# A change to a kernel

A Trainium2 kernel in raw Bass. Each change is traced through the code before it is run; then its result is given, and at the end why.

## The inputs

From the reference program:

~~~python
D_MODEL = 1024
BATCH = 1
SEQ = 512
DEPTH = 1
N_META = 16
ATT_HEADS = 4
ATT_HEAD_DIM = 64
ATT_V_DIM = 2 * ATT_HEAD_DIM
REC_HEADS = 4
REC_DK = 128
REC_DV = 128
ATT_WIDTH = ATT_HEADS * ATT_V_DIM
REC_WIDTH = REC_HEADS * REC_DV
MIX_WIDTH = ATT_WIDTH + REC_WIDTH
COL_SIZES = (
    ATT_HEADS * 2 * ATT_HEAD_DIM,
    ATT_HEADS * 2 * ATT_HEAD_DIM,
    ATT_WIDTH,
    REC_HEADS * REC_DK,
    REC_HEADS * REC_DK,
    REC_WIDTH,
    REC_WIDTH,
)
IN_COLS = sum(COL_SIZES)
SPLIT_POINTS = tuple(int(v) for v in np.cumsum(COL_SIZES)[:-1])
Q_BLOCK = 128
REC_CHUNK = 64
ROPE_THETA = 10000.0
PEER_HEADS = 8
PEER_QUERY_DIM = 256
N_KEYS = 128
N_EXPERTS = N_KEYS * N_KEYS
PEER_TOPK = 16
PEER_BLOCK = 128
EPS = 1e-6
DEPTH_2 = 4
N_MIXERS = 3
EXPAND = 2
D_INNER = EXPAND * D_MODEL
POOL_WINDOWS = (2, 4, 8, 16)
N_POOL_GROUPS = len(POOL_WINDOWS)
POOL_GROUP = D_INNER // N_POOL_GROUPS
CONV_WIDTH = 3
N_HEADS = 16
QK_NOPE_DIM = 128
QK_ROPE_DIM = 64
Q_LORA_RANK = 384
def setup_inputs(seed=0):
    out = dict(first_inputs(seed))
    for name, value in second_inputs(seed + 1).items():
        if name != "x":
            out[name + "_2"] = value
    return out
def setup_inputs(seed=0):
    import zlib
    import numpy as np
    out = dict(_drawn_inputs(seed))
    spreads = {}
    factors = {'diff_lambda_k2': 4.173,
     'pool_norm_2': 2.777,
     'pool_scale_2': 3.941,
     'conv_norm_2': 2.79,
     'mla_norm_2': 8.0,
     'mla_q_norm_2': 8.0,
     'mla_kv_norm_2': 8.0,
     'final_norm_2': 2.795}
    for name, (base, spread) in spreads.items():
        noise = np.random.default_rng([zlib.crc32(name.encode()), seed]).standard_normal(out[name].shape)
        drawn = base * np.exp(spread * noise) if base else spread * noise
        out[name] = __import__('jax').numpy.asarray(drawn.astype(out[name].dtype))
    for name, factor in factors.items():
        out[name] = (out[name] * factor).astype(out[name].dtype)
    return out
~~~

## The kernel

This version passes the check below. Parts that the changes do not touch are left out, as marked.

~~~python
import math
from contextlib import ExitStack
import numpy as np
import concourse.bass as bass
from concourse import mybir
F32 = mybir.dt.float32
F32R = mybir.dt.float32r
BF16 = mybir.dt.bfloat16
PARTS = 3
BATCH = 8
I32 = mybir.dt.int32
U32 = mybir.dt.uint32
# ... lines 13 to 15 left out
P = 128
D = 1024
KD = D // P
T = 512
TT = T // P
M = 16
TM = T + M
TH = T // 2
EPS = 1e-6
# ... lines 25 to 33 left out
KI = DI // P
WINDOWS = (2, 4, 8, 16)
MLA_HEADS = 16
QL, KL = 3, 2
MLA_SCALE = (128 + 64) ** -0.5
COLUMNS = 53200
STAGE = 64
# ... lines 41 to 44 left out
RING = 4
SLAB = 8 * P
# ... lines 47 to 56 left out
SLAB_AT, N_FIRST = _starts(_FIRST, 0)
# ... lines 58 to 68 left out
        for slab in range(start, start + size):
# ... lines 70 to 77 left out
TILE_AT, N_TILES = _starts(
    (("ak", 4), ("aq", 4), ("rf", 4), ("av", 5), ("rq", 4), ("ri", 5), ("rg", 4), ("wo", 8), ("wq", 16), ("sk", 16),
     ("hid", KEYS), ("pin0", 32), ("pgrp0", 16), ("pout0", 8), ("cin", 64), ("cout", 8),
     ("mlat", 6), ("mz", 16), ("mqr", 8), ("mhead", 48), ("mout", 8),
     ("pin1", 32), ("pgrp1", 16), ("pout1", 8)), 0)
# ... lines 83 to 99 left out
def _weight_places(tile):
# ... lines 101 to 103 left out
    first = (QL + KL) * i + (QL if x == "k" else 0)
    return [("w", w // 8, w % 8) for w in range(first, first + (QL if x == "q" else KL))]
def _head_slabs():
    order, last = [], {}
# ... lines 108 to 116 left out
    out, step = {}, 0
    for x in range(RING, len(HEAD_SLABS) + RING):
        step = max(step + 1 if x > RING else 0, step_of.get(HEAD_SLAB_LAST[x - RING], -1) + 1)
# ... lines 120 to 127 left out
    for step, products in at_step.items():
# ... lines 129 to 132 left out
OUT_ORDER, OUT_AT_STEP = _out_order()
# ... lines 134 to 137 left out
        s0, t0 = SLAB_AT[name], TILE_AT[name]
# ... lines 139 to 167 left out
NORMS = (("mix", 8), ("ffn", 8), ("fin1", 0), ("pool0", 8), ("conv", 8), ("mla", 8), ("qlat", 3), ("kvlat", 2), ("pool1", 8), ("fin2", 8))
NORM_I = {name: i for i, (name, _) in enumerate(NORMS)}
NORM_K = dict(NORMS)
NORM_AT, _ = _starts(NORMS, 0)
STREAMED = ("ffn", "pool0", "conv", "mla", "pool1", "fin2")
AHEAD_OF_NORM = ("mix", "ffn", "pool0", "conv", "mla", "pool1")
RAW_AT, _ = _starts([(name, KD) for name in AHEAD_OF_NORM], 0)
RAW_TILES = dict(mix=4, ffn=6, pool0=4, conv=4, mla=6, pool1=4)
SCALED_AT, _ = _starts([(name, RAW_TILES[name]) for name in AHEAD_OF_NORM], 0)
FIRST_OF = dict(mix="ak", ffn="wq", pool0="pin0", conv="cin", mla="mlat", pool1="pin1")
SPLIT_AT, _ = _starts([(name, n) for name, n in NORMS if name in ("mix", "ffn", "pool0", "conv", "mla", "qlat", "kvlat", "pool1")], 0)
# ... lines 179 to 186 left out
def product(pe, out, w, x, start, stop):
    pe.matmul(out, w[1], x[0], start=start, stop=False)
    pe.matmul(out, w[0], x[1], start=False, stop=False)
    return pe.matmul(out, w[0], x[0], start=False, stop=stop)
# ... lines 191 to 197 left out
    def wait(self, n=None):
        self.eng.wait_ge(self.sem, at(self.n if n is None else n, self.i, self.per))
# ... lines 200 to 205 left out
def build(nc, a):
    with ExitStack() as ctx:
        psA = ctx.enter_context(nc.psum_tensor("ring_banks", [P, 4, 512], F32))
        psB = ctx.enter_context(nc.psum_tensor("work_banks", [P, 4, 512], F32))
# ... lines 210 to 225 left out
        def sem(name):
            return ctx.enter_context(nc.semaphore(name))
        hT = region("hT", KD, T)
        xn = region("xn", KD, T)
        spare = region("spare", KD * T)
        xx = rounded("xx", "xn", 2 * KD, T)
# ... lines 232 to 238 left out
        sq = region("sq", 2, TM)
# ... lines 240 to 242 left out
        newt = region("newt", TM)
        token_ms, token_root = [region(f"token_{x}", 2, TT) for x in ("mean", "root")]
        token_rstd = region("token_factor", 2, TT)
        ones = region("ones", P)
        const = region("const", N_CONST)
        par = region("par", N_PAR)
        ident = const[:, 0:P]
# ... lines 250 to 252 left out
        def pcol(name, i=0, n=1):
            c = PAR_AT[name] + i
            return par[:, c:c + n]
# ... lines 256 to 355 left out
        zb_lo = rounded("zb_lo", "zb", KI, T)
# ... lines 357 to 389 left out
        def raw_parts(name, *columns):
            parts = [nc.alloc_sbuf_tensor_at(f"raw_{name}{i}", [P, n, T], F32R, offset=base + 4 * column)[:]
# ... lines 392 to 404 left out
        raw_x = dict(
# ... lines 406 to 408 left out
            conv=raw_parts("conv", (place["y_lo"], KD), (place["y_hi"], KD)),
# ... lines 410 to 437 left out
        z_h = sem("gated_split")
# ... lines 439 to 441 left out
        done = sem("tile_computed")
        out_ = sem("tile_taken")
        sqr = sem("square_ready")
        squ = sem("square_summed")
        tot = sem("streamed_squares_summed")
        n_f = sem("token_factor_ready")
        n_sp = sem("token_factor_spread")
        msr = sem("mean_square_ready")
        roots_in = sem("root_table_in")
        rtr = sem("root_ready")
        xnr = sem("normed_ready")
# ... lines 453 to 530 left out
        s_out = sem("output_written")
        block = ctx.enter_context(nc.Block())
        def slab(s):
            return whi[s % RING], wlo[s % RING]
# ... lines 535 to 540 left out
        def pick(parts, *index):
            return tuple(p[(slice(None),) + index] for p in parts)
        def slab_n(s):
            return s + 1 - 2 * (s > SLAB_AT["sk"])
        def slab_in(eng, s, i=None, per=RING):
            eng.wait_ge(split_v_ if s in VECTOR_SLABS else split, at(LOW_N[s], i, per))
        @block.sync
        def _(sp):
            def load_slab(src, s, j, i=None):
                if s >= RING:
                    step = 0 if i is None else FREED[s] - FREED[s - RING]
                    sp.wait_ge(done, at(FREED[s - RING], i, step))
                piece = src[j] if i is None else src[bass.ds(i * RING + j, 1)].rearrange("o p n -> p (o n)")
                sp.dma_start(slot[s % RING], piece.rearrange("p (k m) -> p k m", k=8)).then_inc(loaded[s % RING], 16)
            def layer(name, n, first=True):
# ... lines 556 to 562 left out
                if name == "mout":
                    for x in range(RING, n):
                        last, k = OUT_ORDER[8 * (x - RING) + 7]
                        if k == 15:
                            sp.wait_ge(done, TILE_AT["mout"] + last + 1)
# ... lines 568 to 581 left out
            for k in range(KD):
                sp.dma_start(hT[:, k, :], a["xT"][:, k, :]).then_inc(s_x[k], 16)
# ... lines 584 to 589 left out
            for name, n in _FIRST[1:]:
                layer(name, n)
                if name == "aq":
                    sp.wait_ge(done, TILE_AT["ak"] + 4)
# ... lines 594 to 603 left out
            def next_u(u, i=None):
                s = U_AT + RING + u
                if u < KEYS - RING:
                    sp.wait_ge(done, at(FREED[s - RING], i, 4))
# ... lines 608 to 618 left out
            last = T // STAGE - 1
            for t in range(T // STAGE):
# ... lines 621 to 626 left out
                if t == last:
                    sp.wait_ge(p_gw[0], (last + 1) // 2 * PIECES * 16)
# ... lines 629 to 632 left out
            sp.wait_ge(p_gw[1], last // 2 * PIECES * 16)
            sp.wait_ge(p_st, STAGE // 4 * (last + 1))
            write_gates(last, 0, p_g0)
# ... lines 636 to 645 left out
            write_gates(last, 1, p_gw[1])
            sp.wait_ge(p_g0, 16)
            group(0, 0, None)
            for u in range(KEYS - TAIL, KEYS):
                next_u(u)
                write_gates(last, u - KEYS + TAIL + 2, p_gw[1])
            for c in range(TAIL + 2, PIECES):
                write_gates(last, c, p_gw[1])
            sp.wait_ge(p_gw[1], last // 2 * PIECES * 16 + (PIECES - 1) * 16)
# ... lines 655 to 657 left out
            with sp.Fori(0, 15) as i:
                for b in range(2):
                    group(2 + b, b, i)
            for s in range(SLAB_AT["pin0"], SLAB_AT["pin0"] + RING):
                load_slab(a["w2"], s, s - N_FIRST - KEYS)
            sp.wait_ge(p_yd, 1)
            sp.dma_start(rcnt, a["counts"]).then_inc(s_tab2, 16)
            for name, n in _SECOND:
                layer(name, n, first=name != "pin0")
# ... lines 667 to 676 stand in the diff
            pool.wait_ge(s_ones, 1)
            def split_slab(s, i=None):
                pool.wait_ge(whr, at(slab_n(s), i, RING))
                w_hi, w_lo = slab(s)
                pool.tensor_tensor(w_lo, slot[s % RING], w_hi.bitcast(F32), ALU.subtract).then_inc(split, 1)
            def split_slabs(s0, n):
                with pool.Fori(0, n // RING) as i:
                    for r in range(RING):
                        split_slab(s0 + r, i)
# ... lines 686 to 712 left out
        def _(pe):
            def norm(name, meta=False):
                n, k0, kn = NORM_I[name], NORM_AT[name], NORM_K[name]
                if n:
                    pe.wait_ge(msr, NORM_I["fin1"] if name == "pool0" else n)
                if name in STREAMED:
                    pe.wait_ge(squ, k0 + kn)
                    for c in range(TT):
                        mm = pe.matmul(psB[:, 3, c:c + 1], newt[:, c * P:(c + 1) * P], ones[:, 0:1], start=True, stop=True)
                    mm.then_inc(tot, 1)
                    return
                for k in range(kn):
                    pe.wait_ge(sqr, k0 + k + 1)
                    if meta:
                        pe.matmul(psB[:, 2, 0:M], ones, sq[:, (k0 + k) % 2, T:TM], start=(k == 0), stop=(k == kn - 1))
                    pe.matmul(psB[:, 3, :], ones, sq[:, (k0 + k) % 2, 0:T],
                              start=(k == 0), stop=(k == kn - 1)).then_inc(squ, 1)
            def spread_tokens(name):
                pe.wait_ge(n_f, STREAMED.index(name) + 1)
                for x in range(2 if name == "pool0" else 1):
                    for c in range(TT):
                        factor = token_rstd[:, x, c:c + 1].to_broadcast([P, P])
                        mm = pe.matmul(psB[:, 2 - x, c * P:(c + 1) * P], factor, ident, start=True, stop=True)
                mm.then_inc(n_sp, 1)
            def sum_heads(first, bank):
                for h in range(HEADS):
                    pe.wait_ge(h_sq, first + h + 1)
# ... lines 740 to 743 left out
            def spread_factor(h, bank):
                for c in range(TT):
                    factor = head_factor[:, h, c:c + 1].to_broadcast([P, P])
                    mm = pe.matmul(psB[:, bank, c * P:(c + 1) * P], factor, ident, start=True, stop=True)
                mm.then_inc(h_sp, 1)
            def free_bank(t, i=None, per=0):
                if t >= RING:
                    pe.wait_ge(out_, at(t - RING + 1, i, per))
                return psA[:, t % RING, :]
            def both_sums(k):
                x = NORM_AT["pool0"] + k
                if k == 0:
                    pe.wait_ge(p_ya, HEADS + 1)
                    pe.wait_ge(msr, NORM_I["fin1"])
                pe.wait_ge(sqr, x + 1)
# ... lines 759 to 761 left out
                mm.then_inc(squ, 1)
            def first_tiles(name):
                s0, t0 = SLAB_AT[FIRST_OF[name]], TILE_AT[FIRST_OF[name]]
                for r in range(RAW_TILES[name]):
# ... lines 766 to 768 left out
                    bank = free_bank(t0 + r)
                    for k in range(8):
# ... lines 771 to 777 left out
                        if k == 7:
                            mm.then_inc(done, 1)
# ... lines 780 to 789 left out
            def first_tiles_of_all():
# ... lines 791 to 794 left out
                for k in range(8):
# ... lines 796 to 801 left out
                    if k == 7:
                        mm.then_inc(done, 1)
# ... lines 804 to 806 left out
                    pe.wait_ge(sqr, k + 1)
                    pe.matmul(psB[:, 3, :], ones, sq[:, k % 2, 0:T], start=k == 0, stop=k == 7).then_inc(squ, 1)
                for r in range(1, 4):
                    slab_in(pe, s0 + r)
                    if r == 2:
                        pe.wait_ge(msr, 1)
# ... lines 813 to 815 left out
            def project8(name, n, x=(xh, xlo), between=None, fresh=None, done_tiles=0):
# ... lines 817 to 842 left out
                first = 4 if fresh or between else 0
# ... lines 844 to 858 left out
            def project16(name, x, ready, base=0):
                s0, t0 = SLAB_AT[name], TILE_AT[name]
                with pe.Fori(0, 2) as i:
                    for r in range(4):
                        bank = free_bank(t0 + r, i, 4)
                        for half in range(2):
                            if r == 0:
                                pe.wait_ge(ready, base + 8 * half + 8)
                            slab_in(pe, s0 + 2 * r + half, i, 8)
                            for k in range(8):
                                mm = product(pe, bank, pick(slab(s0 + 2 * r + half), k),
                                             pick(x, 8 * half + k, slice(0, T)), half + k == 0, half * 8 + k == 15)
                        mm.then_inc(done, 1)
            def tokens_first(name, meta_bank, between):
                s0, t0 = SLAB_AT[name], TILE_AT[name]
                for r in range(4):
                    between(r)
                    slab_in(pe, s0 + r)
                    for t in range(TT + 1):
                        if r == 0 and t < TT:
                            free_bank(t0 + t)
                        bank = psA[:, (t0 + t) % RING, :] if t < TT else psB[0:M, meta_bank, :]
# ... lines 881 to 909 left out
            def filler(name, r, k0, k1):
# ... lines 911 to 913 left out
                bank = psA[:, 0, :]
# ... lines 915 to 965 left out
            def level(lv):
                pe.wait_ge(g_l, lv + 1)
                half = P >> (lv + 1)
# ... lines 969 to 1063 left out
            for r in range(4):
# ... lines 1065 to 1067 left out
                mm.then_inc(done, 1)
            for r in range(4, 8):
                slab_in(pe, s0 + r)
                bank = free_bank(t0 + r)
                for k in range(8):
                    mm = product(pe, bank, pick(slab(s0 + r), k), pick((xh, mixed_lo), k), k == 0, k == 7)
                mm.then_inc(done, 1)
# ... lines 1075 to 1080 left out
            for tt in range(TT):
                for b in range(4):
                    bank = free_bank(t0 + 4 * tt + b)
# ... lines 1084 to 1087 left out
                    mm.then_inc(done, 1)
            def ahead_tile(u, i=None, per=4):
                t = TILE_AT["hid"] + u
                slab_in(pe, U_AT + u, i, per)
                bank = free_bank(t, i, per)
                for k in range(8):
                    mm = product(pe, bank, pick(slab(U_AT + u), k), pick((xh, xlo), k, slice(0, T)), k == 0, k == 7)
                mm.then_inc(done, 1)
            for tt in range(TT):
# ... lines 1097 to 1107 left out
                pe.transpose(b[:, 2 * P:3 * P], gates.rearrange("p h k -> p (h k)"), ident).then_inc(p_tp, 1)
# ... lines 1109 to 1129 left out
            def spread(g, gi, first=False):
                b = g % 2
                for r in range(4):
                    pe.wait_ge(p_w, at(4 * g + r + 1, gi, 8))
                    pe.wait_ge(p_vs, at(4 * g + r + 1, gi, 8))
                    for d in range(KD):
                        mm = product(pe, out_bank(d), pick((vhi[b], vlo[b]), r, slice(d * P, (d + 1) * P)),
                                     (ghi[b][:, :, r, :], glo[b][:, r, :]), first and r == 0, False)
                mm.then_inc(p_y, 1)
            def spread_last(g):
                b = g % 2
                for d in range(KD):
                    for r in range(4):
# ... lines 1143 to 1145 left out
                        mm = product(pe, out_bank(d), pick((vhi[b], vlo[b]), r, slice(d * P, (d + 1) * P)),
# ... lines 1147 to 1150 left out
            spread(0, None, first=True)
# ... lines 1152 to 1157 left out
            def pool_layer(j):
                first_tiles(f"pool{j}")
                project8(f"pin{j}", 32, fresh=(xnr, NORM_AT[f"pool{j}"]), done_tiles=4)
                pe.wait_ge(u_p, 16 * (j + 1))
                name = f"pgrp{j}"
                s0, t0 = SLAB_AT[name], TILE_AT[name]
                with pe.Fori(0, 2) as i:
                    for r in range(4):
                        slab_in(pe, s0 + r, i)
                        for half in range(2):
                            t = 2 * r + half
                            bank = free_bank(t0 + t, i, 8)
                            for k in range(4):
                                x = tuple(v[:, bass.ds(i * 8 + (t // 4 * 4 + k), 1), :].rearrange("p o n -> p (o n)")
# ... lines 1172 to 1178 stand in the diff
            project16("cout", (yh, yb), c_y)
            first_tiles("mla")
            def norm_keys(r):
                if r == 0:
                    norm("kvlat")
            project8("mz", 16, between=norm_keys, fresh=(xnr, NORM_AT["mla"]))
            pe.wait_ge(out_, TILE_AT["mlat"] + 6)
            pe.wait_ge(xnr, NORM_AT["kvlat"] + KL)
            pe.matmul(psB[:, 2, :], rot, lat[:, QL + KL, :], start=True, stop=True).then_inc(s_perm, 1)
# ... lines 1188 to 1192 left out
            for t in range(8):
                bank = free_bank(t0 + t)
                for k in range(QL):
                    w = 3 * t + k
                    if w % 8 == 0:
                        slab_in(pe, s0 + w // 8)
                    mm = product(pe, bank, pick(slab(s0 + w // 8), w % 8), pick((lat_hi, lat_lo), k), k == 0, k == QL - 1)
                mm.then_inc(done, 1)
                if t:
                    rotate_queries(t - 1)
            def head_tile(j):
                ln, (x, i) = (lat_hi, lat_lo), HEAD_TILES[j]
                bank = psA[:, j % 2, :]
                pe.wait_ge(out_, TILE_AT["mhead"] + max(j - 1, 0))
                parts = _weight_places((x, i))
                for k, (kind, slab_i, column) in enumerate(parts):
                    s = SLAB_AT["mhead"] + HEAD_SLABS.index((kind, slab_i))
                    slab_in(pe, s)
                    if x == "v":
                        w = tuple(v.rearrange("p k m -> p (k m)")[:, k * T:(k + 1) * T] for v in slab(s))
                        mm = product(pe, bank, pick(ln, QL + k, slice(i % TT * P, (i % TT + 1) * P)), w, k == 0, k == KL - 1)
# ... lines 1214 to 1216 left out
                mm.then_inc(done, 1)
# ... lines 1218 to 1256 left out
            mout, tout = SLAB_AT["mout"], TILE_AT["mout"]
            def out_product(x):
# ... lines 1259 to 1261 left out
                if k == 0:
# ... lines 1263 to 1266 left out
                    else:
                        free_bank(tout + r)
                if k % 2 == 0:
                    pe.wait_ge(m_y, k // 2 + 1)
                mm = product(pe, psA[:, (tout + r) % RING, :], pick(slab(mout + x // 8), x % 8), pick((xx, mz_lo), k, slice(0, T)),
                             k == 0, k == 15)
                if k == 15:
                    mm.then_inc(done, 1)
# ... lines 1275 to 1287 left out
                    mla_scores(s + 1)
                if n < 2 and tiles:
                    head_tile(tiles[0])
                mla_turn(s)
                if tiles:
                    head_tile(tiles[-1])
                for x in OUT_AT_STEP.get(s, ()):
                    out_product(x)
                mla_weigh(s)
# ... lines 1297 to 1304 stand in the diff
                act.wait_ge(loaded[s % RING], at(16 * (s // RING + 1), i, 16 * per // RING))
                act.activation(whi[s % RING], slot[s % RING], ACT.Copy).then_inc(whr, 1)
            def lat_squares(name, first):
                act.wait_ge(out_, TILE_AT["mlat"] + first + NORM_K[name])
                for k in range(NORM_K[name]):
                    x = NORM_AT[name] + k
                    act.wait_ge(squ, x - 1)
                    act.activation(sq[:, x % 2, 0:T], lat[:, first + k, :], ACT.Square).then_inc(sqr, 1)
            def root_of(name):
                act.wait_ge(msr, NORM_I[name] + 1)
                if name in STREAMED:
                    act.wait_ge(roots_in, STREAMED.index(name) + 1)
                elif name == "fin1":
                    act.wait_ge(roots_in, STREAMED.index("pool0") + 1)
                if name in STREAMED or name == "fin1":
                    x = int(name == "fin1")
                    act.activation(token_root[:, x, :], token_ms[:, x, :], ACT.Abs_reciprocal_sqrt).then_inc(rtr, 1)
                    return
                w = TM if name == "mix" else T
                act.activation(rt[:, 0:w], ms[:, 0:w], ACT.Abs_reciprocal_sqrt).then_inc(rtr, 1)
            def norm(name, ready=None, during=(), behind=(), takes=None, ahead=()):
                k0, kn = NORM_AT[name], NORM_K[name]
                for k in range(kn):
                    if k0 + k >= 2:
                        act.wait_ge(squ, k0 + k - 1)
                    if name == "mix":
                        act.wait_ge(s_x[k], 16)
                    if ready:
                        act.wait_ge(ready[0], ready[1] + k + 1)
                    act.activation(sq[:, (k0 + k) % 2, 0:T], hT[:, k, :], ACT.Square).then_inc(sqr, 1)
                    for s in during[k] if during else ():
                        slab_high(s)
                if name == "mix":
                    act.wait_ge(s_meta, 16)
                    act.activation(meta_sq, hM, ACT.Square).then_inc(xm_q, 1)
                if name in STREAMED:
                    act.activation(token_root[:, 1, 0:1], ones[:, 0:1], ACT.Abs_reciprocal_sqrt).then_inc(roots_in, 1)
# ... lines 1342 to 1375 left out
            def head_root_of(n):
                act.wait_ge(h_ms, n)
                act.activation(head_root, head_ms, ACT.Abs_reciprocal_sqrt).then_inc(h_rt, 1)
            def take_scaled(name, dst, r, func=ACT.Copy):
                act.wait_ge(scl, SCALED_AT[name] + r + 1)
                act.activation(dst, psA[:, (TILE_AT[FIRST_OF[name]] + r) % RING, :], func).then_inc(out_, 1)
            def take(dst, t, i=None, per=0, func=ACT.Copy, rows=P, bank=None):
                act.wait_ge(done, at(t + 1, i, per))
                act.activation(dst, psA[0:rows, t % RING if bank is None else bank, :], func).then_inc(out_, 1)
            def take_key(r):
# ... lines 1386 to 1388 left out
                act.activation(kraw[:, r, M + TH:TM], psB[:, r, 0:TH], ACT.Copy).then_inc(out_, 1)
# ... lines 1390 to 1396 left out
            for r in range(4):
                take(qraw[:, r, :], TILE_AT["aq"] + r)
                slab_high(SLAB_AT["rf"] + r)
                if r == 1:
                    act.activation(late[:, 0, :, 0:TH], xh[:, :, TH:T].bitcast(F32), ACT.Copy).then_inc(late_h, 1)
                if r == 2:
                    act.activation(late[:, 0, :, TH:TH + M], xmh.bitcast(F32), ACT.Copy).then_inc(late_h, 1)
            for r in range(4):
                act.wait_ge(done, TILE_AT["rf"] + r + 1)
                act.activation(kk[:, r, 0:TH], psA[:, (TILE_AT["rf"] + r) % RING, 0:TH], ACT.Sigmoid)
                act.activation(kk[:, r, TH:TM], psB[:, r, 0:TH + M], ACT.Sigmoid).then_inc(out_, 1)
# ... lines 1408 to 1412 left out
            act.wait_ge(done, TILE_AT["av"] + TT + 1)
            for t in range(TT):
                act.activation(av[:, t, :], psA[:, (TILE_AT["av"] + t) % RING, :], ACT.Copy).then_inc(out_, 1)
# ... lines 1416 to 1434 left out
            def take_keys(h):
                act.wait_ge(g_t, h + 1)
                act.activation(kdT[:, h, 0:TT, :], psA[:, 1 + h % 2, :].rearrange("p (a b) -> p a b", b=P), ACT.Copy).then_inc(g_k, 1)
# ... lines 1438 to 1501 left out
            norm("ffn", ready=(out_, TILE_AT["wo"]),
                 during=[(wo + 4 + k,) for k in range(6)] + [(), ()], behind=(wq + 2, wq + 3),
# ... lines 1504 to 1590 left out
            def pairs(s0):
                return [(s0 + 2 * k + 4, s0 + 2 * k + 5) for k in range(7)] + [()]
            mout = SLAB_AT["mout"]
            rest_of_out = [(mout + 7, mout + 8), (mout + 9,), ()] + [(mout + x, mout + x + 1) for x in (10, 12, 14, 16)] + [()]
            def pool_layer(j):
                s0 = SLAB_AT[f"pin{j}"]
                t0 = TILE_AT[f"pin{j}"]
                def first(r):
# ... lines 1599 to 1602 left out
                norm(f"pool{j}", ready=(out_, TILE_AT["mout"]) if j else (p_ya, 0),
                     during=rest_of_out if j else (), behind=(s0 + 2, s0 + 3) if j else (), takes=first)
# ... lines 1605 to 1635 left out
            def lat_root(name):
                act.wait_ge(msr, NORM_I[name] + 1)
                act.activation(rt[:, 0:T], ms[:, 0:T], ACT.Abs_reciprocal_sqrt).then_inc(rtr, 1)
            def lat_highs(name, first):
                for k in range(NORM_K[name]):
                    act.wait_ge(xsc, SPLIT_AT[name] + k + 1)
                    act.activation(lat_hi[:, first + k, :], latn[:, first + k, :], ACT.Copy).then_inc(xhi, 1)
# ... lines 1643 to 1667 left out
            def take_head(j):
# ... lines 1669 to 1674 left out
                take(dst, TILE_AT["mhead"] + j, bank=j % 2)
# ... lines 1676 to 1695 left out
            for s in range(STEPS):
# ... lines 1697 to 1701 left out
                else:
                    copy_turned(s)
                    if s + 1 < STEPS:
                        mla_exp(s + 1)
                if tiles:
                    take_head(tiles[-1])
                if s in HIGH_AT_STEP:
                    slab_high(head0 + HIGH_AT_STEP[s])
# ... lines 1710 to 1716 stand in the diff
            def slab_low(s, i=None, per=RING):
                dve.wait_ge(whr, at(slab_n(s), i, per))
                w_hi, w_lo = slab(s)
                dve.tensor_tensor(w_lo, slot[s % RING], w_hi.bitcast(F32), ALU.subtract).then_inc(split_v_, 1)
            def newton(name, dst, w=T):
                dve.wait_ge(rtr, NORM_I[name] + 1)
                step(dve.scalar_tensor_tensor(newt[:, 0:w], rt[:, 0:w], -0.5, rt[:, 0:w], ALU.mult, ALU.mult))
                step.wait()
                step(dve.tensor_tensor(newt[:, 0:w], newt[:, 0:w], ms[:, 0:w], ALU.mult))
                step.wait()
                step(dve.scalar_tensor_tensor(dst, newt[:, 0:w], 1.5, rt[:, 0:w], ALU.add, ALU.mult))
                step.wait()
            def token_newton(name):
                x = int(name == "fin1")
                mean, root, factor = [v[:, x, :] for v in (token_ms, token_root, token_rstd)]
                dve.wait_ge(rtr, NORM_I[name] + 1)
                step(dve.scalar_tensor_tensor(factor, root, -0.5, root, ALU.mult, ALU.mult))
                step.wait()
                step(dve.tensor_tensor(factor, factor, mean, ALU.mult))
                step.wait()
                return dve.scalar_tensor_tensor(factor, factor, 1.5, root, ALU.add, ALU.mult)
            def token_factors(name):
                first = int(name == "pool0")
                if first:
                    dve.wait_ge(squ, NORM_AT["pool0"] + KD)
                    sums_at = psB[:, 0, 0:2 * TT].rearrange("p (c x) -> p x c", x=2)
                else:
                    dve.wait_ge(tot, STREAMED.index(name) + (name == "ffn"))
                    sums_at = psB[:, 3, 0:TT].unsqueeze(1)
                dve.tensor_scalar(token_ms[:, first, :], sums_at[:, 0, :], 1.0 / D, EPS, ALU.mult, ALU.add).then_inc(msr, 1)
                if name == "pool0":
                    mean, factor = token_ms[:, 0, :], token_rstd[:, 1, :]
# ... lines 1749 to 1754 left out
                    dve.tensor_scalar(mean, mean, EPS, None, ALU.add).then_inc(msr, 1)
                if name == "pool0":
                    step(token_newton(name))
                    step.wait()
                    dve.tensor_tensor(token_rstd[:, 0, :], token_rstd[:, 0, :], token_rstd[:, 1, :], ALU.mult).then_inc(n_f, 1)
                else:
                    token_newton(name).then_inc(n_f, 1)
                dve.wait_ge(n_sp, STREAMED.index(name) + 1)
# ... lines 1763 to 1767 left out
            def scale_first(name, r):
                t = TILE_AT[FIRST_OF[name]] + r
                dve.wait_ge(done, t + 1)
                if name == "mix":
                    dve.tensor_tensor(psA[:, r, 0:TH], psA[:, r, 0:TH], rstd[:, 0:TH], ALU.mult)
                    dve.tensor_tensor(psB[:, r, 0:TH + M], psB[:, r, 0:TH + M], rstd[:, TH:TM], ALU.mult).then_inc(scl, 1)
                    return
                dve.tensor_tensor(psA[:, t % RING, :], psA[:, t % RING, :], rstd[:, 0:T], ALU.mult).then_inc(scl, 1)
            def norm(name, src, dst, g, meta=False, width=D):
                k0, kn = NORM_AT[name], NORM_K[name]
                if name in STREAMED:
                    token_factors(name)
                    factor = psB[:, 2, :]
                else:
                    dve.wait_ge(squ, k0 + kn)
                    w = T
                    if meta:
                        w = TM
                        dve.tensor_scalar(ms[:, T:TM], psB[:, 2, 0:M], 1.0 / width, EPS, ALU.mult, ALU.add)
                    dve.tensor_scalar(ms[:, 0:T], psB[:, 3, :], 1.0 / width, EPS, ALU.mult, ALU.add).then_inc(msr, 1)
                    newton(name, rstd[:, 0:w], w)
                    factor = rstd[:, 0:T]
                if NORM_I[name]:
                    dve.wait_ge(xnr, k0)
                wide = name in SPLIT_AT
                def lo(k):
                    dve.wait_ge(xhi, SPLIT_AT[name] + k + 1)
                    if name.endswith("lat"):
                        x = k + QL * (name == "kvlat")
                        full, low, high = latn[:, x, :], lat_lo[:, x, :], lat_hi[:, x, :]
                    else:
                        full, low, high = normed(name, k), xlo[:, k, :], xh[:, k, :]
                    dve.tensor_tensor(low, full, high.bitcast(F32), ALU.subtract).then_inc(xnr, 1)
                for k in range(kn):
                    if name in FIRST_OF and k in (0, 3, 6):
                        for r in {0: (0, 1), 3: (2,), 6: (3,)}[k]:
                            scale_first(name, r)
                    banks = 2 if name == "mla" else 3
                    if name in STREAMED and wide and k >= banks:
                        dve.wait_ge(xnr, k0 + k - banks + 1)
                    dve.scalar_tensor_tensor(dst(k), src(k), g(k), factor, ALU.mult, ALU.mult).then_inc(xsc if wide else xnr, 1)
                    if wide and k:
                        lo(k - 1)
                if wide:
                    lo(kn - 1)
                for x in range(4, RAW_TILES.get(name, 0)):
                    scale_first(name, x)
                if meta:
                    for k in range(kn):
                        ins = dve.scalar_tensor_tensor(xm[:, k, :], hM[:, k, :], g(k), rstd[:, T:TM], ALU.mult, ALU.mult)
                    ins.then_inc(xm_s, 1)
                    dve.wait_ge(xm_h, 1)
                    dve.wait_ge(xm_s, 1)
                    dve.tensor_tensor(xmlo, xm[:, 0:KD, :], xmh.bitcast(F32), ALU.subtract).then_inc(xm_l, 1)
            def factor_of_heads(n, bank):
                dve.wait_ge(h_su, n)
                sums_of = psB[:, bank, 0:HEADS * TT].rearrange("p (h c) -> p h c", c=TT)
                dve.tensor_scalar(head_ms, sums_of, 1.0 / P, EPS, ALU.mult, ALU.add).then_inc(h_ms, 1)
# ... lines 1826 to 1830 left out
                dve.scalar_tensor_tensor(head_factor, head_factor, 1.5, head_root, ALU.add, ALU.mult).then_inc(h_f, 1)
            def norm_stream(name):
                norm(name, lambda k: hT[:, k, :], lambda k: normed(name, k),
                     lambda k: wfg[:, k:k + 1] if name == "pool0" else pcol(name, k))
            def raw_split(name, k):
# ... lines 1836 to 1839 left out
                dve.scalar_tensor_tensor(low, hT[:, k, :], g, high.bitcast(F32), ALU.mult, ALU.subtract).then_inc(rawr, 1)
            def add_square(name, k):
                x = NORM_AT[name] + k
                dve.wait_ge(sqr, x + 1)
                dve.wait_ge(squ, x)
                total, square = newt[:, 0:T], sq[:, x % 2, 0:T]
                ins = dve.tensor_tensor(total, total, square, ALU.add) if k else dve.tensor_copy(total, square)
                ins.then_inc(squ, 1)
            def add_tiles(name, then, upto=0):
                s0, t0 = SLAB_AT[name], TILE_AT[name]
                for k in range(KD):
                    dve.wait_ge(done, t0 + k + 1)
                    dve.tensor_tensor(hT[:, k, :], hT[:, k, :], psA[:, (t0 + k) % RING, :], ALU.add).then_inc(out_, 1)
                    if then in FIRST_OF:
                        dve.wait_ge(out_, t0 + k + 1)
                        raw_split(then, k)
                    if k:
                        add_square(then, k - 1)
                    for s in range(s0 + 2 * k + 3, min(s0 + 2 * k + 5, upto)):
                        slab_low(s)
                add_square(then, KD - 1)
# ... lines 1861 to 1948 left out
            def key_difference():
                creal = cum[:, :, 0:T].rearrange("p h (c t) -> p h c t", t=P)
                last = creal[:, :, :, P - 1:P].to_broadcast([P, HEADS, TT, P])
# ... lines 1952 to 1957 left out
            def difference(lv):
                half = P >> (lv + 1)
# ... lines 1960 to 1964 left out
            def decayed(lv):
                half = P >> (lv + 1)
# ... lines 1967 to 1970 left out
            def pairs_of(lv):
                half = P >> (lv + 1)
# ... lines 1973 to 2019 left out
            for n in range(1, TT):
                dve.wait_ge(g_u, n + 1)
                dve.wait_ge(g_s, n)
                for h in range(HEADS):
                    ins = dve.scalar_tensor_tensor(state[:, n, h, :], state[:, n - 1, h, :], el[:, h, n - 1:n],
# ... lines 2025 to 2057 left out
            def best16(rows):
                first, cut, second = [], [], []
# ... lines 2060 to 2131 left out
            def onehots(t0, i):
                every = iota16.unsqueeze(1).to_broadcast([P, BATCH, P])
                low = 0
                for x in range(2 * STAGE // BATCH):
# ... lines 2136 to 2144 left out
                    for part, gate_part in enumerate((gate1, gate2, rest2)):
                        ins = dve.tensor_tensor(oneI[:, part, b:b + BATCH, :], hits, row(gate_part), ALU.mult)
                        if part < PARTS - 1:
                            step(ins)
                    ins.then_inc(p_oh, 2)
# ... lines 2150 to 2180 left out
            for d in range(KD):
                dve.wait_ge(p_yd, d + 1)
                bank = psA[:, d, :] if d < 4 else psB[:, d - 4, :]
                dve.tensor_tensor(hT[:, d, :], hT[:, d, :], bank, ALU.add).then_inc(p_ya, 1)
                dve.wait_ge(p_ya, d + 1)
                raw_split("pool0", d)
            def pool_layer(j):
# ... lines 2188 to 2194 left out
                def pool_tile(g, m, i):
# ... lines 2196 to 2215 left out
                    if m >= 2:
                        slab_low(s0 + 2 * m + 4, i)
                for m in range(4):
                    pool_tile(0, m, None)
                if j == 0:
                    for k in range(KD):
                        step(dve.scalar_tensor_tensor(hT[:, k, :], hT[:, k, :], pcol("fin1", k), first_rstd, ALU.mult, ALU.mult))
# ... lines 2223 to 2233 left out
                with dve.Fori(0, 2) as i:
                    step.enter(i, 8)
                    for r in range(8):
                        dve.wait_ge(done, at(t0 + r + 1, i, 8))
                        z = zb[:, bass.ds(i * 8 + r, 1), :].rearrange("p o n -> p (o n)")
                        dve.scalar_tensor_tensor(z, psA[:, (t0 + r) % RING, :],
                                                 par[:, bass.ds(i * 8 + (PAR_AT[f"pscale{j}"] + r), 1)], z,
                                                 ALU.mult, ALU.mult).then_inc(out_, 1)
                        dve.wait_ge(out_, at(t0 + r + 1, i, 8))
                        high = xx[:, bass.ds(i * 8 + r, 1), 0:T].rearrange("p o n -> p (o n)")
                        step(dve.tensor_copy(high, z))
                        step.wait()
                        dve.tensor_tensor(zb_lo[:, bass.ds(i * 8 + r, 1), :].rearrange("p o n -> p (o n)"), z,
                                          high.bitcast(F32), ALU.subtract).then_inc(z_h, 1)
                        if r % 2:
# ... lines 2249 to 2256 stand in the diff
            norm_stream("conv")
            def conv_w(k, m, i):
                c = PAR_AT["convw"] + 16 * k + m
                return par[:, c:c + 1] if i is None else par[:, bass.ds(i + c, 1)]
            def conv_tile(m, i):
                t0, w0 = TILE_AT["cin"] + 4 * m, cin + 4 * m
                c, h, b, z = (cbuf[:, x, :] for x in range(4))
                dve.wait_ge(out_, at(t0 + 2, i, 4))
                step(dve.tensor_tensor(chpad[:, 2:T + 2], c, h, ALU.mult))
                step.wait()
                if m:
                    slab_low(w0 + 3, i)
                step(dve.tensor_scalar(cacc[:, 0, :], chpad[:, 0:T], conv_w(0, m, i), None, ALU.mult))
                step.wait()
                step(dve.scalar_tensor_tensor(cacc[:, 1, :], chpad[:, 1:T + 1], conv_w(1, m, i), cacc[:, 0, :], ALU.mult, ALU.add))
                step.wait()
                step(dve.scalar_tensor_tensor(cacc[:, 0, :], chpad[:, 2:T + 2], conv_w(2, m, i), cacc[:, 1, :], ALU.mult, ALU.add))
                step.wait()
                if m:
                    slab_low(w0 + 4, i)
# ... lines 2277 to 2279 left out
                if m:
                    slab_low(w0 + 5, i)
# ... lines 2282 to 2331 left out
            for t in range(-1, 8):
# ... lines 2333 to 2339 left out
                dve.tensor_tensor(dst, dst, rn, ALU.add).then_inc(s_rope, 1)
# ... lines 2341 to 2354 left out
            def mla_gate(p):
                dve.wait_ge(m_v, TT * (p + 1))
                dve.tensor_tensor(mz[:, 2 * p:2 * p + 2, :], psA[:, 2:4, :], mz[:, 2 * p:2 * p + 2, :], ALU.mult).then_inc(m_z, 1)
            def mla_split(p):
                z, high = mz[:, 2 * p:2 * p + 2, :], xx[:, 2 * p:2 * p + 2, :]
# ... lines 2360 to 2368 left out
                    mla_gate(p - 1)
                if s + 1 < STEPS:
                    mla_max(s + 1)
                    mla_weights(s + 1)
                if n == 1 and p:
                    mla_split(p - 1)
            mla_gate(PAIRS - 1)
            mla_split(PAIRS - 1)
# ... lines 2377 to 2383 stand in the diff
def _slabs(tiles):
    n, _, k, _ = tiles.shape
    flat = tiles.transpose(0, 2, 1, 3).reshape(n * k, P, P)
    return flat.reshape(n * k // 8, 8, P, P).transpose(0, 2, 1, 3).reshape(-1, P, SLAB)
def _columns(v):
    return np.asarray(v).reshape(-1, P).T
def _constants():
    p = np.arange(P)
# ... lines 2392 to 2406 left out
    reset = np.ones((HEADS, TM), np.float32)
# ... lines 2408 to 2414 left out
def _layout(x):
    f = np.ascontiguousarray
    w_in = x["w_in"][0]
    part = {}
    for name, c in zip(("aq", "ak", "av", "rq", "rf", "ri", "rg"), range(0, 7 * 512, 512)):
        part[name] = w_in[:, c:c + 512]
# ... lines 2421 to 2432 left out
    conv = [_slabs(np.stack([c[1], c[2], c[0], c[3]], axis=1).reshape(4 * KI, P, KD, P)),
# ... lines 2434 to 2439 left out
    parts = {("w", i): tiles[8 * i:8 * i + 8].transpose(1, 0, 2).reshape(P, SLAB) for i in range(MLA_HEADS * (QL + KL) // 8)}
# ... lines 2441 to 2472 left out
~~~

## The check

Each version is built for the chip and then run in the instruction-level simulator with its race detector on. The run must end, and the outputs must be finite and agree with the reference within bounds. A version can fail by a data race, a semaphore race, a deadlock, NaN or inf, wrong values, a read of memory that it has not written, or a refusal by the build. The simulator fills memory that was never written with NaN and refuses most reads of bytes that still belong to an earlier tile.

## Change 1, to the kernel above

~~~diff
--- before.py
+++ after.py
@@ -667,10 +667,12 @@
                 if name == "mlat":
                     sp.wait_ge(done, TILE_AT["cout"] + 8)
                     sp.dma_start(posi.bitcast(I32), a["positions"]).then_inc(s_tab2, 16)
-            for k in range(KD):
-                sp.wait_ge(xnr, NORM_AT["fin2"] + k + 1)
-                sp.dma_start(a["out"][:, k, :], xn[:, k, :]).then_inc(s_out, 16)
-            sp.wait_ge(s_out, 16 * KD)
+            for half in range(2):
+                columns = slice(half * TH, half * TH + TH)
+                for k in range(0, KD, 1 + half):
+                    sp.wait_ge(xnr, NORM_AT["fin2"] + half * KD + k + 1)
+                    sp.dma_start(a["out"][:, k, columns], xn[:, k, columns]).then_inc(s_out, 16)
+            sp.wait_ge(s_out, 16 * 2 * KD)
         @block.gpsimd
         def _(pool):
             pool.memset(ones, 1.0).then_inc(s_ones, 1)
@@ -1172,7 +1174,8 @@
                                           for v in (pooledh, pooled))
                                 mm = product(pe, bank, pick(slab(s0 + r), 4 * half + k), x, k == 0, k == 3)
                             mm.then_inc(done, 1)
-                project16(f"pout{j}", (xx, zb_lo), z_h, 16 * j)
+                if j == 0:
+                    project16("pout0", (xx, zb_lo), z_h)
             pool_layer(0)
             first_tiles("conv")
             project8("cin", 64, fresh=(xnr, NORM_AT["conv"]), done_tiles=4)
@@ -1297,8 +1300,50 @@
             for x in range(OUT_AT_STEP[STEPS - 1].stop, len(OUT_ORDER)):
                 out_product(x)
             pool_layer(1)
-            norm("fin2")
-            spread_tokens("fin2")
+            s0, t0 = SLAB_AT["pout1"], TILE_AT["pout1"]
+            for r in range(6):
+                bank = free_bank(t0 + r)
+                for k in range(16):
+                    if r == 0 and k % 8 == 0:
+                        pe.wait_ge(z_h, 16 + k + 8)
+                    if k % 8 == 0:
+                        slab_in(pe, s0 + 2 * r + k // 8)
+                    mm = product(pe, bank, pick(slab(s0 + 2 * r + k // 8), k % 8), pick((xx, zb_lo), k, slice(0, T)), k == 0, k == 15)
+                mm.then_inc(done, 1)
+            last = STREAMED.index("fin2")
+            def half_sums(half, parts):
+                for c in range(TT // 2):
+                    for x, part in enumerate(parts):
+                        mm = pe.matmul(psB[:, 3, c:c + 1], part[:, c * P:(c + 1) * P], ones[:, 0:1],
+                                       start=x == 0, stop=x == len(parts) - 1)
+                mm.then_inc(tot, 1)
+            def half_spread(half):
+                pe.wait_ge(n_f, last + half + 1)
+                for c in range(TT // 2):
+                    factor = token_rstd[:, 0, 2 * half + c:2 * half + c + 1].to_broadcast([P, P])
+                    mm = pe.matmul(psB[:, 2, c * P:(c + 1) * P], factor, ident, start=True, stop=True)
+                mm.then_inc(n_sp, 1)
+            end = NORM_AT["fin2"]
+            for half in range(2):
+                columns = slice(half * TH, half * TH + TH)
+                for r in (6, 7):
+                    bank = (psA[:, (t0 + r) % RING, 0:TH], psB[:, r - 6, 0:TH])[half]
+                    if half == 0:
+                        free_bank(t0 + r)
+                    for k in range(16):
+                        if half == 0 and k % 8 == 0:
+                            slab_in(pe, s0 + 2 * r + k // 8)
+                        if (half, r, k) == (1, 6, 8):
+                            pe.wait_ge(squ, end + 8)
+                            half_sums(0, (newt[:, 0:TH],))
+                        mm = product(pe, bank, pick(slab(s0 + 2 * r + k // 8), k % 8), pick((xx, zb_lo), k, columns), k == 0, k == 15)
+                    mm.then_inc(done, 1)
+                    if (half, r) == (1, 6):
+                        half_spread(0)
+            pe.wait_ge(squ, end + 9)
+            pe.wait_ge(sqr, end + 10)
+            half_sums(1, (newt[:, TH:T], sq[:, 1, 0:TH]))
+            half_spread(1)
         @block.scalar
         def _(act):
             def slab_high(s, i=None, per=RING):
@@ -1710,7 +1755,31 @@
                 if s in OUT_HIGH_AT_STEP:
                     slab_high(SLAB_AT["mout"] + OUT_HIGH_AT_STEP[s])
             pool_layer(1)
-            norm("fin2", ready=(out_, TILE_AT["pout1"]), during=pairs(SLAB_AT["pout1"])[:6] + [(), ()])
+            end, tout, last = NORM_AT["fin2"], TILE_AT["pout1"], STREAMED.index("fin2")
+            slabs = pairs(SLAB_AT["pout1"])[:6]
+            def half_root(half):
+                act.wait_ge(msr, NORM_I["fin2"] + half + 1)
+                act.activation(token_root[:, 0, 2 * half:2 * half + 2], token_ms[:, 0, 2 * half:2 * half + 2],
+                               ACT.Abs_reciprocal_sqrt).then_inc(rtr, 1)
+            for x in range(10):
+                act.wait_ge(squ, end + x - 1)
+                act.wait_ge(out_, tout + x + 1)
+                if x < 6:
+                    act.activation(sq[:, x % 2, 0:T], hT[:, x, :], ACT.Square).then_inc(sqr, 1)
+                    for s in slabs[x]:
+                        slab_high(s)
+                else:
+                    half = (x - 6) // 2
+                    act.activation(sq[:, x % 2, 0:TH], hT[:, 6 + x % 2, half * TH:half * TH + TH], ACT.Square).then_inc(sqr, 1)
+                if x == 5:
+                    act.wait_ge(rtr, NORM_I["fin2"])
+                    act.activation(token_root[:, 1, 0:1], ones[:, 0:1], ACT.Abs_reciprocal_sqrt).then_inc(roots_in, 1)
+                if x == 7:
+                    half_root(0)
+            half_root(1)
+            for k in range(1, KD, 2):
+                act.wait_ge(xnr, end + KD + k + 1)
+                act.dma_start(a["out"][:, k, TH:T], xn[:, k, TH:T]).then_inc(s_out, 16)
         @block.vector
         def _(dve):
             step = Steps(dve, own)
@@ -2249,8 +2318,9 @@
                             slab_low(s0 + r // 2 + 3, i)
                     step.leave(2)
                 s0 = SLAB_AT[f"pout{j}"]
-                add_tiles(f"pout{j}", "fin2" if j else "conv", s0 + 16)
-                dve.wait_ge(out_, TILE_AT[f"pout{j}"] + 8)
+                if j == 0:
+                    add_tiles("pout0", "conv", s0 + 16)
+                    dve.wait_ge(out_, TILE_AT["pout0"] + 8)
             pool_layer(0)
             step(dve.memset(chpad[:, 0:2], 0.0))
             cin = SLAB_AT["cin"]
@@ -2377,7 +2447,54 @@
             add_tiles("mout", "pool1")
             dve.wait_ge(out_, TILE_AT["mout"] + 8)
             pool_layer(1)
-            norm_stream("fin2")
+            s0, t0, end, last = SLAB_AT["pout1"], TILE_AT["pout1"], NORM_AT["fin2"], STREAMED.index("fin2")
+            def add_to(x, k, columns, bank):
+                dve.wait_ge(done, t0 + x + 1)
+                dve.tensor_tensor(hT[:, k, columns], hT[:, k, columns], bank, ALU.add).then_inc(out_, 1)
+            def sum_square(x, columns):
+                dve.wait_ge(sqr, end + x + 1)
+                dve.wait_ge(squ, end + x)
+                total, square = newt[:, columns], sq[:, x % 2, 0:columns.stop - columns.start]
+                ins = dve.tensor_tensor(total, total, square, ALU.add) if x else dve.tensor_copy(total, square)
+                ins.then_inc(squ, 1)
+            for k in range(6):
+                add_to(k, k, slice(0, T), psA[:, (t0 + k) % RING, :])
+                if k:
+                    sum_square(k - 1, slice(0, T))
+                for s in range(s0 + 2 * k + 3, min(s0 + 2 * k + 5, s0 + 16)):
+                    slab_low(s)
+            for s in range(s0 + 15, s0 + 16):
+                slab_low(s)
+            sum_square(5, slice(0, T))
+            first, second = slice(0, TH), slice(TH, T)
+            for k in (6, 7):
+                add_to(k, k, first, psA[:, (t0 + k) % RING, 0:TH])
+                sum_square(k, first)
+            def half_factor(half):
+                mean, root, factor = [v[:, 0, 2 * half:2 * half + 2] for v in (token_ms, token_root, token_rstd)]
+                dve.wait_ge(tot, last + half)
+                dve.tensor_scalar(mean, psB[:, 3, 0:2], 1.0 / D, EPS, ALU.mult, ALU.add).then_inc(msr, 1)
+                dve.wait_ge(rtr, NORM_I["fin2"] + half + 1)
+                step(dve.scalar_tensor_tensor(factor, root, -0.5, root, ALU.mult, ALU.mult))
+                step.wait()
+                step(dve.tensor_tensor(factor, factor, mean, ALU.mult))
+                step.wait()
+                dve.scalar_tensor_tensor(factor, factor, 1.5, root, ALU.add, ALU.mult).then_inc(n_f, 1)
+            def scale_half(half):
+                columns = (first, second)[half]
+                dve.wait_ge(n_sp, last + half + 1)
+                for k in range(KD):
+                    dve.scalar_tensor_tensor(xn[:, k, columns], hT[:, k, columns], pcol("fin2", k), psB[:, 2, 0:TH],
+                                             ALU.mult, ALU.mult).then_inc(xnr, 1)
+            half_factor(0)
+            add_to(8, 6, second, psB[:, 0, 0:TH])
+            sum_square(8, second)
+            dve.wait_ge(out_, t0 + 8)
+            scale_half(0)
+            add_to(9, 7, second, psB[:, 1, 0:TH])
+            half_factor(1)
+            dve.wait_ge(out_, t0 + 10)
+            scale_half(1)
 def _tiles(w):
     k, n = w.shape
     return w.reshape(k // P, P, n // P, P).transpose(2, 1, 0, 3)
~~~

### Trace

1. Hunks in order.
 - SP: `out` leaves in column halves. SP sends half 0 for every k and half 1 for even k. The final `s_out` wait becomes 256.
 - PE `pool_layer`: `project16` stays only for `pout0`.
 - PE tail: pout1 tiles 0 to 5 at full width. Tiles 6 and 7 are split into first halves (psA) and second halves (psB banks 0 and 1). Sums go to psB bank 3 and spread factors to bank 2. Touched: `done`, `tot`, `n_sp`, and waits on `z_h`, `squ`, `sqr`, `n_f`.
 - ACT: ten squares, two roots, odd-k output DMAs. Touched: `sqr`, `roots_in`, `rtr`, `s_out`.
 - DVE `pool_layer`: `add_tiles` stays only for j = 0.
 - DVE tail: ten adds, nine square sums, two factors, two scalings. Touched: `out_`, `squ`, `msr`, `n_f`, `xnr`, `hT`, `newt`, `xn`.

2. Constants. `NORM_AT["fin2"]` = 8+8+0+8+8+8+3+2+8 = 53. `NORM_I["fin2"]` = 9 and `STREAMED.index("fin2")` = 5. Let t0 be `TILE_AT["pout1"]` and s0 its first slab.

3. Does `tot` match? The streamed norms other than pool0 (which uses `squ`) are ffn, conv, mla and pool1, so `tot` is 4 on entry. `half_sums` brings 5 and 6, and DVE waits `last + half` = 5, 6. `n_f` and `n_sp` enter at 5; their waits `last + half + 1` are 6 and 7, each met by one increment per half. `msr` and `rtr` enter at 9; the waits are 10 and 11. All agree.

4. `done` and `out_`. PE increments `done` to t0+6 after six full tiles, to t0+7 and t0+8 for first halves, and to t0+9 and t0+10 for second halves. DVE waits `t0 + x + 1` for x = 0..9, and x = 8, 9 read `psB[:, 0, 0:TH]` and `psB[:, 1, 0:TH]`. PE picks `psB[:, r - 6, 0:TH]` for half 1, the same banks. ACT waits `tout + x + 1` before squaring: x = 6, 7 take hT tiles 6, 7 columns 0:256, and x = 8, 9 take the same tiles at columns 256:512. `free_bank(t0 + 6)` needs `out_` at t0+3, already given by add 2.

5. Is the square ring safe? ACT x overwrites `sq[:, x % 2]` after `squ` ≥ 53+x-1. For x = 8 that is 60, met by sum 6, the last reader of slot 0. For x = 9 it is 61, met by sum 7. DVE sum x waits `sqr` ≥ 53+x+1 and `squ` ≥ 53+x, which also orders the read-modify-write of `newt`. After sum 8, `squ` is 62. PE waits `end + 9` = 62 and `sqr` ≥ 63, then sums `newt[:, TH:T]` and `sq[:, 1, 0:TH]`. The second half therefore includes tiles 0 to 5 from the full sums, tile 6 from x = 8 and tile 7 from the direct square. The first half includes x = 0..7. Nothing is missing or counted twice.

6. Slabs. ACT takes `pairs(...)[:6]`, that is s0+4 to s0+15. DVE lows run 3,4 at k = 0, up to 13,14 at k = 5, then 15: the same set and order that `add_tiles` made. Could slab 15 stall? It needs slab 11 freed, which is last used by tile 5, so `done` = t0+6. DVE has passed that at `add_to(5)`. ACT x = 5 needs `squ` ≥ 57, given by sum 3. It closes. Slabs 12 to 15 are read again in half 1. They fill all four ring slots, and pout1 is the last entry of the visible tile list, so no later slab replaces them. `z_h` waits are 24 and 32, equal to the old base 16 plus 8 and 16. The static `LOW_N[s]` table is left out; `slab_in` with i absent indexes it by the real slab.

7. Cycle test around the halves. PE at (half 1, r 6, k 8) waits `squ` 61, which needs sum 7, ACT x = 7, add 7 and `done` t0+8; all precede it. Then `tot` 5 lets DVE write the mean. ACT runs `half_root(0)` after x = 7, and DVE raises `n_f` to 6. PE raises `done` to t0+9 before `half_spread(0)`, so DVE add 8 does not depend on that spread. ACT x = 8 follows, then sum 8. `scale_half(0)` needs `n_sp` 6, which PE gives once `n_f` is 6. Tile 7's second half gives t0+10, add 9 follows, ACT x = 9, PE sums, `tot` 6, `half_root(1)`, `n_f` 7, `n_sp` 7. No wait points backward.

8. Does `scale_half(0)` destroy PE's moving operand? `xx = rounded("xx", "xn", 2 * KD, T)` lies over `xn`, and PE may still be reading `xx` for tile 7's second half. The rows of both are T elements, so `xx[:, k]` and `xn[:, k]` coincide for k < 8. PE reads `pick((xx, zb_lo), k, columns)` with columns 256:512, while DVE writes 0:256. Every reader of columns 0:256 ended by `done` t0+8, passed in `add_to(7, ...)`. The second scaling follows `done` t0+10. The ranges do not meet.

9. PSUM. The group in psB bank 0 is interrupted at k = 8 by `half_sums(0)` in bank 3. By the Trainium skill's PSUM page, `first_mm` clears bits only in the bank it writes, so the open group survives. In `half_sums(1)` column 0's pair is finished before column 1 starts, so that clear costs nothing. DVE reads bank 0 while PE writes banks 2 and 1, and reads bank 2 while PE writes 1 and 3. `half_sums(1)` into bank 3 follows `n_f` 6, which lies behind DVE's mean read through `msr`, `rtr` and the factor steps. `half_spread(1)` into bank 2 needs `n_f` 7. The factor steps behind it sit after all eight `scale_half(0)` instructions on DVE, whose queue is strict FIFO by the skill's TensorE page, with a cross-engine wait on `rtr` and step waits in between. Earlier MLA users of banks 0 and 1 are partly left out. The whole pool1 layer, with its `out_`, `n_f` and `u_p` waits, stands between.

10. Small operands. `token_ms`, `token_root` and `token_rstd` use columns 2h:2h+2 of row 0, and `half_spread` reads `2 * half + c`. `psB[:, 3, 0:2]` and `psB[:, 2, 0:TH]` match what PE wrote. ACT's table touch writes `token_root[:, 1, 0:1]`, disjoint from row 0, so the missing `roots_in` wait exposes nothing. Each DVE instruction has at most one PSUM tensor input.

11. hT before scaling. `dve.wait_ge(out_, t0 + 8)` covers all first halves, and `out_` ≥ t0+10 covers the second halves of tiles 6 and 7.

12. Output. `xnr` goes from 53 to 69. SP waits 54..61, then 62, 64, 66, 68; ACT waits `end + KD + k + 1` = 63, 65, 67, 69. DMAs number 8+4+4 = 16, and 16 × 16 = 256 = `16 * 2 * KD`. Two queues share `s_out`, but the only wait asks for the full total, so no partial count can satisfy it. DRAM columns are disjoint.

13. Weighing. No count, bank or buffer came out wrong. The riskiest access is the early write of `xn[:, k, 0:TH]` over `xx` under a running product. The `columns` slice in the PE product and DVE's earlier wait for `done` at t0+8 close it. What remains is in omitted tables and earlier psB readers. The forecast is that the version passes.

Verdict before the run: it passes the check (chance of passing: 88 in 100).

### Result

The version passed the check. It also gave the right result on a Trainium2 chip.

## Why change 1 passed

A near version deadlocked:

~~~text
DeadlockException: Deadlock detected!
simulate(): machine quiescent with 46 timeline(s) still parked — deadlock:
  core 0 I-14133: parked on SemWait { wait: SyncWait { sync_type: semaphore, id: 142, ant_name: Some("token_factor_ready"), wait_mode: sem_ge_imm, wait_value: Some(6), wait_reg: None }, receive_overhead_ns: 29 }
  cor
~~~

From that version to this one:

~~~diff
--- before.py
+++ after.py
@@ -1775,5 +1775,5 @@
                     act.wait_ge(rtr, NORM_I["fin2"])
                     act.activation(token_root[:, 1, 0:1], ones[:, 0:1], ACT.Abs_reciprocal_sqrt).then_inc(roots_in, 1)
-                if x == 8:
+                if x == 7:
                     half_root(0)
             half_root(1)
~~~

The easiest place to break is the exchange of the first half's factor. On DVE, `half_factor(0)` stands before `add_to(8, 6, second, psB[:, 0, 0:TH])`. It raises `msr` to 10 and waits `dve.wait_ge(rtr, NORM_I["fin2"] + half + 1)`, also 10. That increment comes from ACT's `half_root(0)`.

With `if x == 7`, ACT needs only `out_` at `tout + 8` and `squ` at 59 before it enters the root. Adds 0 to 7 and sums 0 to 5 give both before `half_factor(0)` begins.

With `if x == 8`, ACT must first pass `act.wait_ge(out_, tout + x + 1)`, now `tout + 9`. Only `add_to(8, ...)` raises it, and DVE cannot reach that while it waits for the root. ACT and DVE wait on each other, so `n_f` stays at 5. PE then parks in `half_spread(0)` at `last + half + 1` = 6, which is the printed `token_factor_ready` wait of 6. The visible part of the message names only this wait; the ACT and DVE pair follows from the code. The deciding rule also comes from the code: each engine's stream meets its waits in program order, so a root must not stand behind a wait that its consumer satisfies later.

The trace in hindsight. The forecast was right. Step 7 decided it: it places `half_root(0)` after x = 7, before ACT's x = 8, and has DVE raise `n_f` to 6 before add 8. It does not spell out the edge from x = 8 back to add 8, though step 4 gives ACT's wait `tout + x + 1`. One clause of step 9 is false but harmless: PE cannot write bank 3 while DVE reads bank 2 in `scale_half(0)`, because `half_sums(1)` waits for ACT's x = 9, which needs add 9, and add 9 stands after `scale_half(0)` on DVE. The other steps hold. Step 6 rested on the left-out `LOW_N` and `FREED` tables, and step 9 on left-out earlier users of psB banks 0 and 1. The pass settles these doubts for the simulator; the chip run shows only a right result there.

To carry over. When a reduction is split into halves that pass between engines, check each producer's place in its own stream: nothing before it may wait on an increment that its consumer makes only after receiving the result.
